# A change to a kernel

A Trainium2 kernel in raw Bass. Each change is traced through the code before it is run; then its result is given, and at the end why.

## The inputs

From the reference program:

~~~python
D_MODEL = 1024
BATCH = 1
SEQ = 256
DEPTH = 2
GRID_W = 64
CTX_LEN = 256
EPS = 1e-6
ROPE_BASE = 10000.0
QBLOCK = 128
N_MOD = 6
MLA_HEADS = 4
MLA_Q_RANK = 256
MLA_KV_RANK = 128
MLA_NOPE = 64
MLA_ROPE = 32
MLA_V = 64
MLA_SCALE = (MLA_NOPE + MLA_ROPE) ** -0.5
SWA_HEADS = 4
SWA_KV_HEADS = 2
SWA_HEAD_DIM = 64
SWA_WINDOW = 128
SWA_SCALE = SWA_HEAD_DIM ** -0.5
DIFF_HEADS = 4
DIFF_QK = 32
DIFF_V = 64
DIFF_SCALE = DIFF_QK ** -0.5
POOL_WINDOWS = (2, 4, 8, 16)
POOL_GROUP = 64
MIX_A = MLA_HEADS * MLA_V
MIX_B = SWA_HEADS * SWA_HEAD_DIM
MIX_C = DIFF_HEADS * DIFF_V
MIX_D = len(POOL_WINDOWS) * POOL_GROUP
D_MIX = MIX_A + MIX_B + MIX_C + MIX_D
IN_SIZES = (MLA_Q_RANK, MLA_KV_RANK, MLA_ROPE,
            SWA_HEADS * SWA_HEAD_DIM, SWA_KV_HEADS * SWA_HEAD_DIM, SWA_KV_HEADS * SWA_HEAD_DIM,
            2 * DIFF_HEADS * DIFF_QK, 2 * DIFF_HEADS * DIFF_QK, DIFF_HEADS * DIFF_V,
            MIX_D)
D_IN = sum(IN_SIZES)
N_EXPERT_GROUPS = 4
D_EXPERT = 512
def setup_inputs(seed: int = 0) -> dict:
    key = jax.random.key(seed)
    ks = jax.random.split(key, 24)
    f32 = jnp.float32
    def nrm(k, shape, scale):
        return jax.random.normal(k, shape, f32) * scale
    return {
        "x": nrm(ks[0], (BATCH, SEQ, D_MODEL), 1.0),
        "c": nrm(ks[1], (BATCH, D_MODEL), 1.0),
        "ctx": nrm(ks[2], (BATCH, CTX_LEN, D_MODEL), 1.0),
        "c_ctx": nrm(ks[3], (D_MODEL,), 1.0),
        "ada_w": nrm(ks[4], (DEPTH, D_MODEL, N_MOD * D_MODEL), 0.5 * D_MODEL ** -0.5),
        "ada_b": nrm(ks[5], (DEPTH, N_MOD * D_MODEL), 0.02),
        "norm_g": 1.0 + nrm(ks[6], (DEPTH, 4, D_MODEL), 0.05),
        "w_in": nrm(ks[7], (DEPTH, D_MODEL, D_IN), D_MODEL ** -0.5),
        "mla_q_gain": 1.0 + nrm(ks[8], (DEPTH, MLA_Q_RANK), 0.05),
        "mla_kv_gain": 1.0 + nrm(ks[9], (DEPTH, MLA_KV_RANK), 0.05),
        "mla_w_uq": nrm(ks[10], (DEPTH, MLA_Q_RANK, MLA_HEADS * (MLA_NOPE + MLA_ROPE)), MLA_Q_RANK ** -0.5),
        "mla_w_ukv": nrm(ks[11], (DEPTH, MLA_KV_RANK, MLA_HEADS * (MLA_NOPE + MLA_V)), MLA_KV_RANK ** -0.5),
        "swa_sink": nrm(ks[12], (DEPTH, SWA_HEADS), 0.5),
        "diff_lambda": nrm(ks[13], (DEPTH, 4, DIFF_QK), 0.1),
        "diff_subln": 1.0 + nrm(ks[14], (DEPTH, DIFF_V), 0.05),
        "pool_w": nrm(ks[15], (DEPTH, len(POOL_WINDOWS), POOL_GROUP, POOL_GROUP), POOL_GROUP ** -0.5),
        "pool_scale": 1.0 + nrm(ks[16], (DEPTH, MIX_D), 0.1),
        "w_out": nrm(ks[17], (DEPTH, D_MIX, D_MODEL), D_MIX ** -0.5),
        "router_gw": nrm(ks[18], (DEPTH, D_MODEL, N_EXPERT_GROUPS), D_MODEL ** -0.5),
        "router_gb": nrm(ks[19], (DEPTH, N_EXPERT_GROUPS), 0.01),
        "router_ew": nrm(ks[20], (DEPTH, D_MODEL, N_EXPERTS), D_MODEL ** -0.5),
        "router_eb": nrm(ks[21], (DEPTH, N_EXPERTS), 0.01),
        "exp_w_gu": nrm(ks[22], (DEPTH, N_EXPERTS, D_MODEL, 2 * D_EXPERT), D_MODEL ** -0.5),
        "exp_w_down": nrm(ks[23], (DEPTH, N_EXPERTS, D_EXPERT, D_MODEL), D_EXPERT ** -0.5),
    }
def setup_inputs(seed=0):
    import zlib
    import numpy as np
    out = dict(_drawn_inputs(seed))
    spreads = {}
    factors = {'mla_kv_gain': 8.0,
     'swa_sink': 64.0,
     'router_gb': 3.499,
     'diff_subln': 5.161,
     'router_eb': 5.585}
    for name, (base, spread) in spreads.items():
        noise = np.random.default_rng([zlib.crc32(name.encode()), seed]).standard_normal(out[name].shape)
        drawn = base * np.exp(spread * noise) if base else spread * noise
        out[name] = jnp.asarray(drawn.astype(out[name].dtype))
    for name, factor in factors.items():
        out[name] = (out[name] * factor).astype(out[name].dtype)
    return out
~~~

## The kernel

This version passes the check below. Parts that the changes do not touch are left out, as marked.

~~~python
import concourse.bass as bass
from concourse import mybir
from contextlib import ExitStack
import numpy as np
F32 = mybir.dt.float32
BF16 = mybir.dt.bfloat16
I32 = mybir.dt.int32
ALU = mybir.AluOpType
ACT = mybir.ActivationFunctionType
AX = mybir.AxisListType
ds = bass.ds
P = 128
D = 1024
KD = D // P
SEQ = 256
NTOK = 512
# ... lines 17 to 19 left out
HEADS = 4
# ... lines 21 to 28 left out
BLK = 32
MORE = NTOK // BLK - 1
QUADS = P // BLK
# ... lines 32 to 108 left out
    def mark(self, family, *keys, by=1):
        self.count[family] = self.count.get(family, 0) + by
        for key in keys:
            assert key not in self.where, key
            self.where[key] = (family, self.count[family])
        return self.sem(family), by
# ... lines 115 to 123 left out
def hybrid_block(nc, A, out, known=None):
    ctx = ExitStack()
    with ctx:
        M = Marks(nc, ctx, known)
        mark, at, sem = M.mark, M.at, M.sem
        def sb(name, shape, dt=F32):
            return ctx.enter_context(nc.sbuf_tensor(name, shape, dt))
# ... lines 131 to 133 left out
        y_rows = scratch("y_rows", (BLK * (MAXBLK + 1), D))
# ... lines 135 to 139 left out
        x_tok = sb("x_tok", [P, 4, D])
# ... lines 141 to 145 left out
        def part(region, lo, n, s=None, **kw):
            a = region[:, lo:lo + n]
            return a.rearrange(s, **kw) if s else a
# ... lines 149 to 155 stand in the diff
                    ("va", 4 * 256, "p (t c) -> p t c", dict(t=4)), ("bk", NTOK, None, {}),
                    ("bq", 2 * SEQ, "p (j t) -> p j t", dict(j=2)), ("bqz", 4 * n, "p (h t) -> p h t", dict(h=4)),
                    ("bv", 4 * P, "p (t c) -> p t c", dict(t=4)), ("dk", 2 * NTOK, "p (h t) -> p h t", dict(h=2)),
# ... lines 159 to 161 left out
        extra = sb("extra", [P, 4 * D])
        dg_last = part(extra, 0, 2 * SEQ)
        up = [part(extra, 512 + j * 2 * PADW, 2 * PADW, "p (a t) -> p a t", a=2) for j in range(2)]
        w_uq = part(extra, 1664, 768, "p (j n) -> p j n", j=2)
        w_ukv = part(extra, 2432, 512)
        w_pool = part(extra, 2944, 2 * P, "p (j n) -> p j n", j=2)
# ... lines 168 to 174 stand in the diff
            for name, width, s, kw in attention_places(n):
                if n == SEQ and name == "dk":
                    o = 8 * D
# ... lines 178 to 193 left out
        h_scaled = [part(R1, i * D, D) for i in range(2)]
        amp2_row, gate1_row = part(R1, 2 * D, D), part(R1, 3 * D, D)
# ... lines 196 to 198 left out
        lat = sb("lat", [P, 4 * NTOK])
        cq = part(lat, 0, 2 * NTOK, "p (j t) -> p j t", j=2)
        ckv = part(lat, 2 * NTOK, NTOK)
# ... lines 202 to 207 stand in the diff
        om = [part(lat, i * 4 * 256, 4 * 256, "p (q c) -> p q c", q=4) for i in range(2)]
        probT = [part(r, o + i * NTOK, NTOK, "p (k q) -> p k q", k=4) for r, o in ((R1, 4 * NTOK), (lat, 2 * NTOK)) for i in range(2)]
        pab = part(spare_w, NTOK, 4 * PADW)
        pa, pb = (part(spare_w, NTOK + i * 2 * PADW, 2 * PADW, "p (j t) -> p j t", j=2) for i in range(2))
        h_out = pab[:, 0:D]
        o = NTOK + 4 * PADW
        sq = [part(spare_w, o + i * NTOK, NTOK) for i in range(2)]
        shift2_row = part(spare_w, o, 2 * NTOK)
# ... lines 216 to 250 left out
        rs = sb("rs", [P, 40, 4])
# ... lines 252 to 258 left out
        place_hot = part(lat, 0, 8 * BLK, "p (i s) -> p i s", i=8)
        hot0 = part(lat, 2 * NTOK, 4 * BLK, "p (t s) -> p t s", t=4)
        block_id = part(lat, 3 * NTOK, 8 * COLS, "p (i b) -> p i b", i=8)
        h_last = [x_tok[:, 2 + tt, :] for tt in range(2)]
        place_last, place_token, place_weight, hot_parts = (part(lat, o, 4 * BLK, "p (i s) -> p i s", i=4) for o in (896, 1664, 1792, 1920))
        block_last = part(lat, 1152, 4 * COLS, "p (i b) -> p i b", i=4)
        hot = part(lat, 1024, 2 * BLK, "p (t s) -> p t s", t=2)
# ... lines 266 to 273 left out
        psum = ctx.enter_context(nc.psum_tensor("psum", [P, 8, 512], F32))
        RING, B_SUM, B_ADA = range(6), 6, 7
        B_ROWS, B_GU, B_TABLE, B_Y, B_OUT = 0, 1, 2, 3, range(4, 8)
# ... lines 277 to 320 left out
        for L in range(DEPTH):
# ... lines 322 to 364 left out
        def _(pe):
# ... lines 366 to 648 left out
            def turn_out(L, tt):
                for half in range(2):
                    pe.wait_ge(*at("x", L, 1, tt, half))
                    t = take("xt", L, tt, half, banks=spare())
                    for i in range(4):
                        k = 4 * half + i
                        mm = nc.tensor.transpose(t[:, i * P:(i + 1) * P], x_tok[:, tt, k * P:(k + 1) * P], ident)
# ... lines 656 to 681 left out
            def route(L):
# ... lines 683 to 686 left out
                nc.tensor.matmul(t[:, 0:n], C("before"), chosen[:, 0:n], start=True, stop=False)
# ... lines 688 to 692 left out
                for i in range(nt):
                    for a in range(QUADS):
                        mm = nc.tensor.matmul(t[BLK * a:BLK * a + BLK, 0:4], hot0[:, i, :], ones[:, 0:4],
# ... lines 696 to 699 left out
                for i in range(2 * nt):
                    for a in range(QUADS):
                        mm = nc.tensor.matmul(t[BLK * a:BLK * a + BLK, 0:COLS], place_hot[:, i, :], block_id[:, i, :],
                                              start=(i == 0), stop=(i == 2 * nt - 1), skip_group_check=True)
                mm.then_inc(*mark(S, ("filled", "st", L)))
            def select(g):
                pe.wait_ge(sem("hot_ready"), g + 1)
                if not isinstance(g, int):
                    pe.sem_inc(sem("pe_hold"), 1)
                for tt in range(2):
                    moving = h_last[tt].rearrange("p (k a r) -> p a k r", k=KD, a=QUADS)
                    for a in range(QUADS):
                        mm = nc.tensor.matmul(psum[BLK * a:BLK * a + BLK, B_ROWS, 0:256], hot[:, tt, :], moving[:, a, :, :],
                                              start=(tt == 0), stop=(tt == 1), skip_group_check=True)
                mm.then_inc(sem("selected"), 1)
            def route_last():
                L, S, nt = 1, "pe_route1", 2
                for bank in (B_ROWS, B_GU, B_Y, *B_OUT):
                    if bank in last_read:
# ... lines 719 to 723 left out
                nc.tensor.matmul(t[:, 0:n], C("before"), chosen[:, 0:n], start=True, stop=False)
# ... lines 725 to 727 left out
                for tt in range(nt):
                    pe.wait_ge(*at("h_tile", L, tt))
                select(0)
            def slot_tables():
                L, S = 1, "pe_route1"
                for job, key, places_ in ((("st", L), ("slot_hot", L), place_token), (("wt", L), ("place_weight", L), place_weight)):
                    pe.wait_ge(*at(*key))
                    t = take(*job, banks=(B_TABLE,))
                    for i in range(4):
                        for a in range(QUADS):
                            mm = nc.tensor.matmul(t[BLK * a:BLK * a + BLK, 0:COLS], places_[:, i, :], block_last[:, i, :],
                                                  start=(i == 0), stop=(i == 3), skip_group_check=True)
                    mm.then_inc(*mark(S, ("filled", *job)))
            def experts_last():
                L = 1
                gu_ps, y_ps = psum[:, B_GU, :], psum[:, B_Y, :]
                x_ready, act_ready, actT_ready = sem(f"x_ready{L}"), sem(f"act_ready{L}"), sem(f"actT_ready{L}")
                gu_done, y_done, y_copied = sem(f"gu_done{L}"), sem(f"y_done{L}"), sem(f"y_copied{L}")
                def gate_up(g, place, landed=None, in_extra=False):
                    pe.wait_ge(act_ready, g + 1)
                    pe.sem_inc(sem("pe_hold"), 1)
                    pe.wait_ge(x_ready, g + 1)
                    for k in range(KD):
                        w = w_extra if in_extra and k < 4 else w_gu[place][k // 4]
                        if landed is not None and k % 4 == 0:
# ... lines 753 to 759 stand in the diff
                    mm.then_inc(gu_done, 1)
                def down(done, place):
# ... lines 762 to 764 left out
                    for b in range(4):
                        for j in range(QUADS):
                            mm = nc.tensor.matmul(y_ps[BLK * j:BLK * j + BLK, 0:256], actT[:, b, :], w_dn[place][:, b, j * 256:(j + 1) * 256],
                                                  start=(b == 0), stop=(b == 3), skip_group_check=True)
                    mm.then_inc(y_done, 1)
                def add_rows(count):
# ... lines 771 to 773 left out
                    for tt in range(2):
                        for j in range(QUADS):
                            mm = nc.tensor.matmul(psum[:, B_OUT[j], tt * 256:(tt + 1) * 256], hot_weight[BLK * j:BLK * j + BLK, tt * P:(tt + 1) * P],
                                                  y_sb[0][BLK * j:BLK * j + BLK, :], start=False, stop=True, skip_group_check=True)
# ... lines 778 to 811 left out
            def experts(L):
                for bank in (1, 3):
                    pe.wait_ge(*at(*last_read[bank]))
                gu_ps, y_ps = psum[:, 1, :], psum[:, 3, :]
                x_ready, act_ready, actT_ready = sem(f"x_ready{L}"), sem(f"act_ready{L}"), sem(f"actT_ready{L}")
                gu_done, y_done, y_copied = sem(f"gu_done{L}"), sem(f"y_done{L}"), sem(f"y_copied{L}")
                def gate_up(g, place, landed=None, in_extra=False):
                    pe.wait_ge(act_ready, g + 1)
                    pe.sem_inc(sem("pe_hold"), 1)
                    pe.wait_ge(x_ready, g + 1)
                    for k in range(KD):
                        w = w_extra if in_extra and k < 4 else w_gu[place][k // 4]
                        if landed is not None and k % 4 == 0:
# ... lines 825 to 831 stand in the diff
                    mm.then_inc(gu_done, 1)
                def down(g, place):
                    pe.wait_ge(y_copied, g + 1)
                    pe.sem_inc(sem("pe_hold"), 1)
                    pe.wait_ge(actT_ready, g + 1)
                    for b in range(4):
                        for j in range(QUADS):
                            mm = nc.tensor.matmul(y_ps[BLK * j:BLK * j + BLK, 0:256], actT[:, b, :], w_dn[place][:, b, j * 256:(j + 1) * 256],
# ... lines 840 to 913 left out
        def small_weights(eng, L, S):
            for j in range(2):
                src = A["mla_w_uq"][L].rearrange("(j p) (h c) -> p j h c", p=P, h=HEADS)[:, j, :, :]
                for at_col, lo, hi in ((0, 0, MLA_NOPE), (2 * P, MLA_NOPE, MLA_QK)):
                    dst = w_uq[:, j, at_col:at_col + HEADS * (hi - lo)].rearrange("p (h c) -> p h c", h=HEADS)
                    eng.dma_start(dst, src[:, :, lo:hi]).then_inc(*mark(S, by=16))
            eng.dma_start(w_ukv[:, :], A["mla_w_ukv"][L]).then_inc(*mark(S, by=16))
            eng.dma_start(w_rt[:, :, 0:4], A["router_gw"][L].rearrange("(k p) n -> p k n", p=P)).then_inc(*mark(S, by=16))
            eng.dma_start(w_rt[:, :, 4:20], A["router_ew"][L].rearrange("(k p) n -> p k n", p=P)).then_inc(*mark(S, by=16))
# ... lines 923 to 936 left out
        def _(act):
# ... lines 938 to 953 left out
            def norm_stats(L, tt, junk):
                S = f"act_norm{L}"
                a(junk, x_tok[:, tt, :], ACT.Square, accum_out=rs[:, 26, tt:tt + 1]).then_inc(*mark(S, ("x_sq", L, tt)))
                act.wait_ge(*at("x_sq", L, tt))
                a(rs[:, 28, tt:tt + 1], rs[:, 26, tt:tt + 1], ACT.Ln, scale=1.0 / D, bias=C("eps")).then_inc(*mark(S, ("x_ln", L, tt)))
                act.wait_ge(*at("x_ln", L, tt))
                a(rs[:, 29, tt:tt + 1], rs[:, 28, tt:tt + 1], ACT.Exp, scale=-0.5).then_inc(*mark(S, ("x_rstd", L, tt)))
# ... lines 961 to 982 left out
            def copy(S, dst, job, n=NTOK, lo=0, hi=P, scale=1.0, keys=()):
                src = read(act, *job)[lo:hi, 0:n]
                a(dst, src, ACT.Copy, scale=scale).then_inc(*mark(S, ("read", *job), *keys))
            def project(L):
# ... lines 987 to 989 left out
                if L:
                    act.wait_ge(*at("h_tile", 0, 3))
# ... lines 992 to 1034 left out
            def latent_projections(L):
# ... lines 1036 to 1052 left out
                for name, dst, src in (("kr", kas[L], [kr[64:96, :]] * HEADS), ("qr", qas[L], [qr[MLA_ROPE * h:MLA_ROPE * (h + 1), 0:SEQ] for h in range(HEADS)])):
                    act.wait_ge(*at("roped", L, name))
                    for h in range(HEADS):
                        a(dst[64:96, h, 0:src[h].shape[1]], src[h], ACT.Copy).then_inc(*mark(S, (name + "_out", L, h)))
# ... lines 1057 to 1144 left out
            def route(L):
# ... lines 1146 to 1149 left out
                a(rs[:, 7, 0:nt], rs[:, 6, 0:nt], ACT.Exp).then_inc(*mark(S, ("top_exp", L)))
            def experts(L):
                gu_done, silu_ready = sem(f"gu_done{L}"), sem(f"silu_ready{L}")
                y_done, y_copied = sem(f"y_done{L}"), sem(f"y_copied{L}")
                def silu(g):
                    act.wait_ge(gu_done, g + 1)
                    a(silu_g, psum[:, 1, 0:P], ACT.Silu).then_inc(silu_ready, 1)
                def y_out(n, par):
                    act.wait_ge(y_done, n)
                    act.wait_ge(sem(f"y_stored{par}{L}"), ((n + 1) >> 1) * (16 * QUADS))
                    a(y_sb[par], psum[:, 3, 0:256], ACT.Copy).then_inc(y_copied, 1)
# ... lines 1161 to 1166 left out
                for par in range(2):
                    act.sem_inc(sem(f"y_stored{par}{L}"), 16 * QUADS)
# ... lines 1169 to 1181 left out
            def experts_last():
# ... lines 1183 to 1185 left out
                def silu(g):
                    act.wait_ge(gu_done, g + 1)
                    a(silu_g, psum[:, B_GU, 0:P], ACT.Silu).then_inc(silu_ready, 1)
                def y_out(n):
                    act.wait_ge(y_done, n)
                    act.wait_ge(sem("rows_added"), n)
                    a(y_sb[0], psum[:, B_Y, 0:256], ACT.Copy).then_inc(y_copied, 1)
                act.wait_ge(*at("hot_zero"))
                act.wait_ge(sem("banks_free"), 1)
                a(psum[:, 4:8, :].rearrange("p b c -> p (b c)"), hot_weight[:, 0:1].to_broadcast([P, 2048]), ACT.Copy).then_inc(*mark("act_zero", ("banks_zero",)))
# ... lines 1196 to 1206 left out
            def combine_last():
# ... lines 1208 to 1213 left out
                a(rs[:, 21, 0:2], rs[:, 20, 0:2], ACT.Ln, scale=1.0 / D, bias=C("eps")).then_inc(*mark(S, ("y_ln", L)))
                act.wait_ge(*at("y_ln", L))
                a(rs[:, 22, 0:2], rs[:, 21, 0:2], ACT.Exp, scale=-0.5).then_inc(*mark(S, ("y_rstd", L)))
            def combine(L):
                S, nt = f"act_comb{L}", tiles(L)
                def y_stats(tt):
                    act.wait_ge(*at("y_sum", L, tt))
                    a(yb[tt], ya[tt], ACT.Square, accum_out=rs[:, 20, tt:tt + 1]).then_inc(*mark(S, ("y_sq", L, tt)))
                    act.wait_ge(*at("y_sq", L, tt))
                    a(rs[:, 21, tt:tt + 1], rs[:, 20, tt:tt + 1], ACT.Ln, scale=1.0 / D, bias=C("eps")).then_inc(*mark(S, ("y_ln", L, tt)))
                    act.wait_ge(*at("y_ln", L, tt))
                    a(rs[:, 22, tt:tt + 1], rs[:, 21, tt:tt + 1], ACT.Exp, scale=-0.5).then_inc(*mark(S, ("y_rstd", L, tt)))
# ... lines 1226 to 1234 left out
            with nc.allow_non_contiguous_dma(reason="small vectors"):
                act.dma_start(c_sb[:, 0, :], A["c"].rearrange("o (p k) -> p (o k)", p=P)).then_inc(*mark("dma_c", by=16))
                act.dma_start(c_sb[:, 1, :], A["c_ctx"].rearrange("(p k) -> p k", p=P)).then_inc(*mark("dma_c", ("c",), by=16))
                lo, hi = CST["soon"]
                act.dma_start(cst[:, lo:hi], A["constants"][:, lo:hi]).then_inc(*mark("dma_soon", ("soon",), by=16))
# ... lines 1240 to 1247 left out
            def rest_of_loads():
                with nc.allow_non_contiguous_dma(reason="small vectors"):
                    _, lo = CST["soon"]
                    act.wait_ge(*at("staged", item_no[("in", 0, 0)]))
                    act.dma_start(cst[:, lo:], A["constants"][:, lo:CST["loaded"][1]]).then_inc(*mark("dma_const", ("const",), by=16))
                    small_weights(act, 0, "dma_small0")
                    for L in range(DEPTH):
                        for dst, src in ((rt_b[:, L, 0:4], A["router_gb"][L]), (rt_b[:, L, 4:20], A["router_eb"][L]),
# ... lines 1256 to 1258 left out
                            act.dma_start(dst, src.partition_broadcast(P)).then_inc(*mark("dma_rows", by=16))
# ... lines 1260 to 1293 left out
        def _(v):
            tt_, ts, stt = nc.vector.tensor_tensor, nc.vector.tensor_scalar, nc.vector.scalar_tensor_tensor
            red = nc.vector.tensor_reduce
            def ada_rows(S, L, r):
# ... lines 1298 to 1303 left out
                nc.vector.tensor_copy(ada_sb[:, :], psum[:, B_ADA, :]).then_inc(*mark(S, ("ada_sb", L, r)))
# ... lines 1305 to 1317 left out
            def ada_columns(S, L, r):
                t = read(v, "adaT", L, r).rearrange("p (q g c) -> p q g c", q=4, g=4)
                for q in range(4):
                    dst = mod[L][:, r * 16:(r + 1) * 16, :].rearrange("p (g q) s -> p q g s", q=4)[:, q, :, :]
# ... lines 1322 to 1327 left out
                if r == 0:
                    stt(amp[L][:, 0, :, :], mod[L][:, 8:16, :], 1.0, gains(0), ALU.add, ALU.mult).then_inc(*mark(S, ("amp", L, 0)))
                elif r == 1:
                    tt_(amp[L][:, 1, :, :], mod[L][:, 16:24, :], gains(1), ALU.mult).then_inc(*mark(S, ("amp", L, 1)))
                else:
                    tt_(amp[L][:, 3, :, :], mod[L][:, 40:48, :], gains(3), ALU.mult)
                    stt(amp[L][:, 2, :, :], mod[L][:, 32:40, :], 1.0, gains(2), ALU.add, ALU.mult).then_inc(*mark(S, ("amp", L, 2)))
            roped = []
            def rope(S, L, name):
# ... lines 1337 to 1348 left out
                else:
                    tt_(x, rope_c[i][lo:hi, :], rope_s[i][lo:hi, :], ALU.add).then_inc(*mark(S, ("roped", L, name)))
            def latents(L):
# ... lines 1352 to 1357 left out
                stt(ckv, ckv, vecT[:, 68 + L:69 + L], rstd[:, :], ALU.mult, ALU.mult).then_inc(*mark(S, ("ckvn", L)))
# ... lines 1359 to 1379 left out
            def mix(L):
# ... lines 1381 to 1398 left out
                def weigh(u):
# ... lines 1400 to 1403 left out
                    if kind == "swa":
                        v.wait_ge(*at("sink", L, u))
                        tt_(s_[:, 2:3], s_[:, 2:3], s_[:, 4:5], ALU.add).then_inc(*mark(S, ("denom", L, u)))
                        v.wait_ge(*at("denom", L, u))
                    if kind == "diff":
                        nc.vector.reciprocal(s_[:, 5:6], s_[:, 3:4]).then_inc(*mark(S, ("r1", L, u)))
                        v.wait_ge(*at("r1", L, u))
                        stt(s_[:, 6:7], s_[:, 2:3], s_[:, 5:6], neg_lam[:, L:L + 1], ALU.mult, ALU.mult).then_inc(*mark(S, ("c1", L, u)))
# ... lines 1412 to 1452 left out
            def diff_sums(L, q):
# ... lines 1454 to 1460 left out
                red(dstat[:, q, 0:4], tmp.rearrange("p (h c) -> p h c", h=HEADS), AX.X, ALU.add).then_inc(*mark(S, ("dsum", L, q)))
# ... lines 1462 to 1468 left out
            def add_out(L):
                S, n = f"v_out{L}", tiles(L)
                def update(tt):
                    v.wait_ge(*at("gate1_row", L, tt // 2))
                    v.wait_ge(*at(("o", L, tt), "rstd"))
                    if tt >= 2:
                        v.wait_ge(*at("h_tile", L, tt - 2))
                    for half in range(2):
                        c = slice(half * 512, half * 512 + 512)
                        t = h_scaled[tt % 2][:, c]
                        stt(t, read(v, "ot", L, tt, half), rs[:, 17, tt:tt + 1], gate1_row[:, c], ALU.mult, ALU.mult)\
                            .then_inc(*mark(S, ("read", "ot", L, tt, half)))
                        v.wait_ge(*at("read", "ot", L, tt, half))
                        tt_(x_tok[:, tt, c], x_tok[:, tt, c], t, ALU.add).then_inc(*mark(S, ("x", L, 1, tt, half)))
                def evict(tt):
                    src = read(v, "xt", L, tt, 1).rearrange("p (k t) -> p k t", k=4)
                    nc.vector.tensor_copy(hT[:, 4:8, tt * P:(tt + 1) * P], src).then_inc(*mark(S, ("read", "xt", L, tt, 1), ("xT", L, tt, 1)))
                def scale(tt):
# ... lines 1487 to 1493 stand in the diff
                    v.wait_ge(*at(("x2", L, tt), "rstd"))
                    dst = lg[:, 0:20 * n].rearrange("p (g t j) -> p g t j", g=5, t=n)[:, :, tt, :]
                    stt(dst, read(v, "lg", L, tt)[:, 0:20].rearrange("p (g j) -> p g j", g=5), rs[:, 36, tt:tt + 1],
                        rt_c[:, tt // 2, :].rearrange("p (g j) -> p g j", g=5), ALU.mult, ALU.add)\
                        .then_inc(*mark(S, ("read", "lg", L, tt)))
                def rank_tile(tt):
# ... lines 1500 to 1509 left out
                    tt_(over_t, over_t, tied_t, ALU.add).then_inc(*mark(S, ("ahead", L, tt)))
                    v.wait_ge(*at("ahead", L, tt))
                    red(rank[:, 0:20 * n].rearrange("p (g t j) -> p g t j", g=5, t=n)[:, :, tt, :],
                        over_t.rearrange("p (g j i) -> p g j i", g=5, i=4), AX.X, ALU.add).then_inc(*mark(S, ("rank", L, tt)))
# ... lines 1514 to 1525 left out
            def x_turn(L, par):
                nc.vector.transpose(xgT[:, :, :].rearrange("p k s -> p (k s)"), xg[par]).then_inc(sem(f"x_ready{L}"), 1)
            def route(L):
# ... lines 1529 to 1540 left out
                step(nc.vector.tensor_tensor_scan(prefix[:, 0:ne], C(f"within{L}"), chosen[:, 0:ne], 0.0, ALU.mult, ALU.add),
# ... lines 1542 to 1544 left out
                if L == 0:
                    tt_(rs[:, 38, 0:nt], C(f"token{L}")[:, 0:nt], chosen[:, 0:nt], ALU.mult).then_inc(*mark(S, ("token0", L)))
# ... lines 1547 to 1572 left out
                if L:
                    v.sem_inc(sem("hot_ready"), 1)
                    v.sem_inc(sem(f"act_ready{L}"), 1)
# ... lines 1576 to 1580 left out
                if L == 0:
                    first = read(v, "s0", L)
                    ts(slot_col[:, 0:1], first[:, 0:1], C("quad"), None, ALU.add).then_inc(*mark(S, ("read", "s0", L), ("slot0", L)))
# ... lines 1584 to 1595 left out
                tt_(in_block[:, 0:n2, :], spos_f[:, 0, 0:n2].unsqueeze(2).to_broadcast([P, n2, BLK]),
                    C("count")[:, 0:BLK].unsqueeze(1).to_broadcast([P, n2, BLK]), ALU.is_equal).then_inc(*mark(S, ("place_hot", L)))
# ... lines 1598 to 1600 left out
                tt_(in_token[:, 0:n2, :], in_block[:, 0:n2, :], C(f"token{L}").unsqueeze(2).to_broadcast([P, n2, BLK]), ALU.mult)\
# ... lines 1602 to 1605 left out
                for off, src in ((T_NB, nb32[:, 1:17]), (T_START, start32[:, 0:16]), (T_CUM, start32[:, 1:17]), (T_TOTAL, start32[:, 16:17])):
                    ins = ts(tabs[L][:, off:off + src.shape[1]], src, 1.0 / BLK, None, ALU.mult)
                step(ins, ("tab", L))
                if L == 0:
                    t = read(v, "st", L)
                    ts(slots[:, :], t[:, 0:COLS], C("quad"), None, ALU.add).then_inc(*mark(S, ("read", "st", L), ("slots", L)))
                    v.wait_ge(sem(f"gathered0{L}"), 16)
                    x_turn(L, 0)
                    v.sem_inc(sem(f"act_ready{L}"), 1)
                    weights_head()
                v.wait_ge(*at("g_exp", L))
                step(red(s1(3), r4[:, 1, 0:nt, :], AX.X, ALU.add))
                step(nc.vector.reciprocal(s1(4), s1(3)))
                v.wait_ge(*at("top_exp", L))
                step(ts(s1(5), s1(7), 1.0, None, ALU.add))
# ... lines 1621 to 1623 left out
                if L:
                    step(tt_(place_weight.rearrange("p (w t) s -> p w t s", w=2), place_last.rearrange("p (w t) s -> p w t s", w=2),
                             rs[:, 9:11, 0:nt].unsqueeze(3).to_broadcast([P, 2, nt, BLK]), ALU.mult), ("place_weight", L))
                    for which, job in enumerate(("st", "wt")):
                        nc.vector.tensor_copy(slot_table[:, :, which], read(v, job, L)[:, 0:COLS]).then_inc(*mark(S, ("read", job, L)))
            def rows_turn(count):
# ... lines 1630 to 1632 left out
                nc.vector.transpose(xgT[:, :, :].rearrange("p k s -> p (k s)"), psum[:, B_ROWS, 0:256]).then_inc(sem("x_ready1"), 1)
            def hot_rows(g):
                in_g = block_last[:, :, ds(g, 1)].to_broadcast([P, 4, BLK])
                tt_(hot_parts, place_last, in_g, ALU.mult).then_inc(sem("hot_parts"), 1)
                v.wait_ge(sem("hot_parts"), g)
                tt_(hot, hot_parts[:, 0:2, :], hot_parts[:, 2:4, :], ALU.add).then_inc(sem("hot_ready"), 1)
            def experts_last():
                L = 1
                gu_done, silu_ready = sem(f"gu_done{L}"), sem(f"silu_ready{L}")
                act_ready, actT_ready, y_done = sem(f"act_ready{L}"), sem(f"actT_ready{L}"), sem(f"y_done{L}")
# ... lines 1643 to 1645 left out
                    nc.vector.tensor_copy(slot_now.unsqueeze(1), slot_table[:, ds(n - 1, 1), :]).then_inc(sem("slot_now"), 1)
                    v.wait_ge(sem("slot_now"), n)
                    ts(hot_weight, C("tokens"), slot_now[:, 0:1], slot_now[:, 1:2], ALU.is_equal, ALU.mult).then_inc(sem("hot_weighted"), 1)
# ... lines 1649 to 1655 stand in the diff
                        v.sem_inc(sem("v_hold"), 1)
                    v.wait_ge(act_ready, g + 2)
                    nc.vector.transpose(actT[:, :, :].rearrange("p b s -> p (b s)"), act_rows).then_inc(actT_ready, 1)
# ... lines 1659 to 1667 left out
            def combine_last():
# ... lines 1669 to 1671 left out
                for tt in range(2):
                    dst = ya[tt].rearrange("p (j c) -> p j c", j=4)
                    stt(dst, psum[:, 4:8, tt * 256:(tt + 1) * 256], rs[:, 22, tt:tt + 1], gate3_row[0].rearrange("p (j c) -> p j c", j=4),
                        ALU.mult, ALU.mult).then_inc(*mark(S, ("y_norm", L, tt)))
                v.wait_ge(*at("y_norm", L, 1))
                tt_(ya[1], ya[1], x_tok[:, 1, :], ALU.add).then_inc(*mark(S, ("x", L, 2, 1)))
            def experts(L):
                x_ready, gu_done, silu_ready = sem(f"x_ready{L}"), sem(f"gu_done{L}"), sem(f"silu_ready{L}")
                act_ready, actT_ready, y_done = sem(f"act_ready{L}"), sem(f"actT_ready{L}"), sem(f"y_done{L}")
                def block(g, par):
                    v.wait_ge(sem(f"gathered{1 - par}{L}"), ((g + 1) >> 1) * 16 + 16)
                    v.sem_inc(sem("v_hold"), 1)
# ... lines 1684 to 1690 stand in the diff
                    v.wait_ge(act_ready, g + 2)
                    nc.vector.transpose(actT[:, :, :].rearrange("p b s -> p (b s)"), act_rows).then_inc(actT_ready, 1)
                    v.wait_ge(actT_ready, g + 1)
# ... lines 1694 to 1700 left out
                nc.vector.memset(rs[:, 31, 0:1], 0.0).then_inc(*mark(f"v_comb{L}", ("banks_out", L)))
            def combine(L):
                S, nt = f"v_comb{L}", tiles(L)
                def add(tt):
                    v.wait_ge(*at("ya", L, tt))
                    ts(ya[tt], ya[tt], rs[:, 9, tt:tt + 1], None, ALU.mult).then_inc(*mark(S, ("y1", L, tt)))
                    v.wait_ge(*at("y1", L, tt))
                    v.wait_ge(*at("yb", L, tt))
                    stt(ya[tt], yb[tt], rs[:, 10, tt:tt + 1], ya[tt], ALU.mult, ALU.add).then_inc(*mark(S, ("y_sum", L, tt)))
                def add_to_x(tt):
                    v.wait_ge(*at("gate3_row", L, tt // 2))
                    v.wait_ge(*at("y_rstd", L, tt))
                    stt(ya[tt], ya[tt], rs[:, 22, tt:tt + 1], gate3_row[tt // 2], ALU.mult, ALU.mult).then_inc(*mark(S, ("y_norm", L, tt)))
                    v.wait_ge(*at("y_norm", L, tt))
                    dst = x_tok[:, tt, :] if L == 0 else ya[tt]
                    tt_(dst, ya[tt], x_tok[:, tt, :], ALU.add).then_inc(*mark(S, ("x", L, 2, tt)))
                for s in range(nt // 2):
                    pair = (2 * s, 2 * s + 1)
                    for tt in pair:
                        add(tt)
# ... lines 1721 to 1725 left out
            def scale_rows(S, L, tt, dst):
                v.wait_ge(*at("x_rstd", L, tt))
                ts(dst, x_tok[:, tt, :], rs[:, 29, tt:tt + 1], None, ALU.mult).then_inc(*mark(S, ("xs", L, tt)))
            def shared_rows():
# ... lines 1730 to 1739 left out
                red(dls[:, :], dlp[:, :, :, :].rearrange("p l a c -> p (l a) c"), AX.X, ALU.add).then_inc(*mark(S, ("lam_dots",)))
                v.wait_ge(*at("lam_exp"))
                for L in range(DEPTH):
                    ins = stt(neg_lam[:, L:L + 1], dlp[:, L, 1, 0:1], -LAM_INIT[L], dlp[:, L, 0, 0:1], ALU.add, ALU.subtract)
# ... lines 1744 to 1747 left out
            ts(c_t[:, :, :], c_t[:, :, :], 1.0, None, ALU.add).then_inc(*mark(S0, ("c1",)))
# ... lines 1749 to 1790 left out
        def _(g_):
            gt = nc.gpsimd.tensor_tensor
# ... lines 1793 to 1798 left out
            def cosines(L):
                S = f"g_rope{L}"
                order = ["kr", "bk", "bq0", "bq1", "qr", "dq0", "dk0", "dq1", "dk1"]
                for n, name in enumerate(order):
# ... lines 1803 to 1808 left out
                    gt(rope_c[n % 2][lo:hi, :], x, C("cos_" + kind)[lo:hi, :], ALU.mult).then_inc(*mark(S, ("x_cos", L, name)))
            def pooling(L, j):
# ... lines 1811 to 1816 left out
                def widen(dst, src, lo, hi, half, r=0):
                    step(gt(dst[r:, 0:ns, lo:hi], src[r:, 0:ns, lo - half:hi - half], src[r:, 0:ns, lo + half:hi + half], ALU.add))
# ... lines 1819 to 1821 left out
                step(gt(pa[:, 0:ns, 1:PADW], up[j][:, 0:ns, 0:PADW - 1], up[j][:, 0:ns, 1:PADW], ALU.add))
# ... lines 1823 to 1829 left out
                for r, src in ((0, pa), (64, pb)):
                    for s in range(ns):
                        step(gt(d[r:r + 64, s, :], src[r:r + 64, s, 16:16 + SEQ], inv_count[r:r + 64, j, :], ALU.mult))
                step(gt(d[:, 0:ns, :], d[:, 0:ns, :], up[j][:, 0:ns, 16:16 + SEQ], ALU.subtract), ("dg", L, j))
            def vectors(L):
# ... lines 1835 to 1845 left out
                for s in range(2):
                    gt(w_rta[:, s, :, :], w_rt[:, :, :], amp[L][:, 2, :, s].unsqueeze(2).to_broadcast([P, KD, 20]), ALU.mult)
                    ins = gt(w_rtb[:, :, s, :], w_rt[:, :, :], mod[L][:, 24:32, s].unsqueeze(2).to_broadcast([P, KD, 20]), ALU.mult)
# ... lines 1849 to 1852 left out
            def vector_row(L, which, s, dst, key):
                src = vec_out[L].rearrange("(j k) p -> j (k p)", k=KD)[2 * which + s]
                g_.dma_start(dst, src.partition_broadcast(P)).then_inc(*mark(f"dma_{key}{s}", (key, L, s), by=16))
            def route(L):
# ... lines 1857 to 1860 left out
                vector_row(L, ROW_SHIFT2, 0, shift2_row, "shift2_row")
                g_.wait_ge(*at("filled", "o", L, len(units(L)) - 1))
                vector_row(L, ROW_AMP2, 0, amp2_row, "amp2_row")
                for tt in range(nt):
                    g_.wait_ge(*at("h_scaled", L, tt))
                    if tt == 1 and nt > 2:
                        vector_row(L, ROW_GATE1, 1, gate1_row, "gate1_row")
# ... lines 1868 to 1881 stand in the diff
                        vector_row(L, ROW_SHIFT2, 1, shift2_row, "shift2_row")
            def experts_last():
                L = 1
# ... lines 1885 to 1890 left out
                gt(ya[0], ya[0], x_tok[:, 0, :], ALU.add).then_inc(*mark("g_out", ("x", L, 2, 0)))
            def experts(L):
                x_ready, col_ready = sem(f"x_ready{L}"), sem(f"col_ready{L}")
                h_parts = h_rows[L].rearrange("t (a c) -> (t a) c", a=QUADS)
# ... lines 1895 to 1923 left out
                for par in range(2):
                    g_.wait_ge(sem(f"y_stored{par}{L}"), ((total + (1 - par)) >> 1) * (16 * QUADS) + 16 * QUADS)
                g_.sem_inc(sem("hold"), 1)
                g_.wait_ge(*at("banks_out", L))
                for tt in range(q_tokens(L) // P):
                    for which, dst in ((0, ya[tt]), (1, yb[tt])):
                        g_.indirect_dma_start(dst, None, y_rows,
# ... lines 1931 to 1938 left out
            for half in range(2):
                g_.dma_start(y_rows.rearrange("(p n) (h d) -> p n h d", p=P, h=2)[:, :, half, :],
                             A["constants"][:, lo:hi].unsqueeze(1).to_broadcast([P, y_rows.shape[0] // P, D // 2]))\
# ... lines 1942 to 1955 left out
        def _(sp):
            def load(n):
# ... lines 1958 to 1960 left out
                    last = max(i for i in range(n) if buffers[i] == buf)
                    sp.wait_ge(*at("used", last))
                dst = staged(it) if it[0] != "ada" else stage[buf].rearrange("p (k c) -> p k c", k=2)
# ... lines 1964 to 1971 stand in the diff
                src = {"lo": pick(gu)[:, 0:4, :], "hi": pick(gu)[:, 4:8, :], "dn": pick(dn)}[piece]
                sp.dma_start(dst, src).then_inc(sem(f"w_{piece}{place}"), 16)
            sp.dma_start(x_tok[:, 0:2, :], A["x"][0].rearrange("(t p) d -> p t d", p=P)).then_inc(*mark("dma_x0", ("x_rows", 0), by=16))
            sp.dma_start(x_tok[:, 2:4, :], A["ctx"][0].rearrange("(t p) d -> p t d", p=P)).then_inc(*mark("dma_x1", ("x_rows", 1), by=16))
            load(0)
            for L in range(DEPTH):
                lo, hi = (1, n_stage0) if L == 0 else (n_stage0, len(items))
                if L:
# ... lines 1980 to 1983 left out
                    for done in (DONE["hi"], DONE["dn"]):
# ... lines 1985 to 2005 left out
                if L == 0:
                    sp.wait_ge(*at("filled", "s", L, last, 1))
                    load_piece(L, 1, 1, "dn")
                sp.wait_ge(*at("filled", "o", L, last))
                sp.wait_ge(*at("filled", "pool", L, 1))
                load_piece(L, 0, 0, "dn")
                for n in (hi - 2, hi - 1):
                    sp.wait_ge(*at("used", n))
                for piece in (("lo", "dn") if L else ("lo", "hi")):
                    load_piece(L, 1, 1, piece)
                sp.wait_ge(*at("filled", "lg", L, tiles(L) - 1))
                for tt in range(tiles(L)):
                    sp.wait_ge(*at("h_tile" if L else "h_stored", L, tt))
                load_piece(L, 2, 2, "lo")
                if L == 0:
# ... lines 2021 to 2027 stand in the diff
                    cum = sp.value_load(tabs[L][0:1, ds(triple * 3 + (T_CUM - 3 + place), 1)], min_val=1, max_val=MAXBLK)
                    for piece, done in DONE.items():
                        if isinstance(triple, int) and (place, piece) == (0, "lo") and triple < 3:
# ... lines 2031 to 2049 left out
_INS = ['x', 'c', 'ctx', 'c_ctx', 'ada_w', 'ada_b', 'norm_g', 'w_in', 'mla_q_gain', 'mla_kv_gain', 'mla_w_uq',
        'mla_w_ukv', 'swa_sink', 'diff_lambda', 'diff_subln', 'pool_w', 'pool_scale', 'w_out', 'router_gw',
        'router_gb', 'router_ew', 'router_eb', 'exp_w_gu', 'exp_w_down']
# ... lines 2053 to 2069 left out
~~~

## The check

Each version is built for the chip and then run in the instruction-level simulator with its race detector on. The run must end, and the outputs must be finite and agree with the reference within bounds. A version can fail by a data race, a semaphore race, a deadlock, NaN or inf, wrong values, a read of memory that it has not written, or a refusal by the build. The simulator fills memory that was never written with NaN and refuses most reads of bytes that still belong to an earlier tile.

## Change 1, to the kernel above

~~~diff
--- before.py
+++ after.py
@@ -149,7 +149,7 @@
         PIECES = ("lo", "hi", "dn")
         pieces = [{name: part(W[i], n * 4 * D, 4 * D) for n, name in enumerate(PIECES)} for i in range(2)]
         pieces.append({"lo": hT[:, :, :].rearrange("p k t -> p (k t)"), "hi": R1[:, :], "dn": spare_w[:, :]})
-        w_gu = [[w[name].rearrange("p (k c b j r) -> p k j c b r", k=4, c=2, b=4, j=QUADS) for name in PIECES[0:2]] for w in pieces]
+        w_gu = [[w[name].rearrange("p (k c j f) -> p k j c f", k=4, c=2, j=QUADS) for name in PIECES[0:2]] for w in pieces]
         w_dn = [w["dn"].rearrange("p (k n) -> p k n", k=4) for w in pieces]
         def attention_places(n):
             return (("qa", 4 * n, "p (h t) -> p h t", dict(h=4)), ("ka", 4 * NTOK, "p (h t) -> p h t", dict(h=4)),
@@ -168,7 +168,7 @@
         w_rta = part(extra, 3200, 2 * KD * 20, "p (a k c) -> p a k c", a=2, k=KD)
         w_rt = part(extra, 3520, KD * 20, "p (k c) -> p k c", k=KD)
         row_sb = part(extra, 3680, P)
-        w_extra = extra[:, :].rearrange("p (k c b j r) -> p k j c b r", k=4, c=2, b=4, j=QUADS)
+        w_extra = extra[:, :].rearrange("p (k c j f) -> p k j c f", k=4, c=2, j=QUADS)
         places = {name: [] for name, *_ in attention_places(NTOK)}
         for n in (NTOK, SEQ):
             o = 0
@@ -202,6 +202,7 @@
         kr = part(lat, 3 * NTOK, NTOK)
         y_sb = [part(lat, i * 256, 256) for i in range(2)]
         silu_g, act_rows = (part(lat, 512 + i * P, P) for i in range(2))
+        act_by_b = act_rows.rearrange("p (b r) -> p r b", b=4)
         actT = part(lat, 768, P, "p (b s) -> p b s", b=4)
         xg = [part(lat, 896 + i * 256, 256) for i in range(2)]
         xgT = part(lat, 896 + 2 * 256, KD * BLK, "p (k s) -> p k s", k=KD)
@@ -753,7 +754,7 @@
                             pe.wait_ge(sem("w_extra" if in_extra and k < 4 else f"w_{('lo', 'hi')[k // 4]}{place}"), landed[k // 4])
                             pe.sem_inc(sem("pe_hold"), 1)
                         for j in range(QUADS):
-                            mm = nc.tensor.matmul(gu_ps[BLK * j:BLK * j + BLK, 0:256], xgT[:, k, :], w[:, k % 4, j, :, :, :],
+                            mm = nc.tensor.matmul(gu_ps[BLK * j:BLK * j + BLK, 0:256], xgT[:, k, :], w[:, k % 4, j, :, :],
                                                   start=(k == 0), stop=(k == KD - 1), skip_group_check=True)
                         if k == KD // 2 - 1:
                             mm.then_inc(sem(f"lo_done{L}"), 1)
@@ -825,7 +826,7 @@
                             pe.wait_ge(sem("w_extra" if in_extra and k < 4 else f"w_{('lo', 'hi')[k // 4]}{place}"), landed[k // 4])
                             pe.sem_inc(sem("pe_hold"), 1)
                         for j in range(QUADS):
-                            mm = nc.tensor.matmul(gu_ps[BLK * j:BLK * j + BLK, 0:256], xgT[:, k, :], w[:, k % 4, j, :, :, :],
+                            mm = nc.tensor.matmul(gu_ps[BLK * j:BLK * j + BLK, 0:256], xgT[:, k, :], w[:, k % 4, j, :, :],
                                                   start=(k == 0), stop=(k == KD - 1), skip_group_check=True)
                         if k == KD // 2 - 1:
                             mm.then_inc(sem(f"lo_done{L}"), 1)
@@ -1487,7 +1488,11 @@
                     v.wait_ge(*at("amp2_row", L, tt // 2))
                     v.wait_ge(*at(("x2", L, tt), "rstd"))
                     v.wait_ge(*at("x", L, 1, tt, 1))
-                    stt(h_last[tt] if L else h_scaled[tt % 2], x_tok[:, tt, :], rs[:, 36, tt:tt + 1], amp2_row, ALU.mult, ALU.mult)\
+                    dst, x_, amp_ = h_scaled[tt % 2], x_tok[:, tt, :], amp2_row
+                    if L:
+                        dst = h_last[tt].rearrange("p (k c) -> p c k", k=KD)
+                        x_, amp_ = (y.rearrange("p (c k) -> p c k", k=KD) for y in (x_, amp_))
+                    stt(dst, x_, rs[:, 36, tt:tt + 1], amp_, ALU.mult, ALU.mult)\
                         .then_inc(*mark(S, ("h_scaled", L, tt)))
                 def logits(tt):
                     v.wait_ge(*at("read", "rt_c", L))
@@ -1649,7 +1654,7 @@
                 def block(g):
                     v.wait_ge(silu_ready, g + 1)
                     v.sem_inc(sem("v_hold"), 1)
-                    tt_(act_rows, silu_g, psum[:, B_GU, P:2 * P], ALU.mult).then_inc(act_ready, 1)
+                    tt_(act_by_b, silu_g.rearrange("p (r b) -> p r b", b=4), psum[:, B_GU, P:2 * P].rearrange("p (r b) -> p r b", b=4), ALU.mult).then_inc(act_ready, 1)
                     rows_turn(g + 2)
                     if not isinstance(g, int):
                         v.wait_ge(y_done, g)
@@ -1684,7 +1689,7 @@
                     v.wait_ge(gu_done, g + 1)
                     x_turn(L, 1 - par)
                     v.wait_ge(silu_ready, g + 1)
-                    tt_(act_rows, silu_g, psum[:, 1, P:2 * P], ALU.mult).then_inc(act_ready, 1)
+                    tt_(act_by_b, silu_g.rearrange("p (r b) -> p r b", b=4), psum[:, 1, P:2 * P].rearrange("p (r b) -> p r b", b=4), ALU.mult).then_inc(act_ready, 1)
                     if not isinstance(g, int) or g:
                         v.wait_ge(y_done, g)
                         v.sem_inc(sem("v_hold"), 1)
@@ -1868,14 +1873,15 @@
                         vector_row(L, ROW_AMP2, 1, amp2_row, "amp2_row")
                     if L:
                         g_.wait_ge(*at("shift2_row", L, 0))
-                        gt(h_last[tt], h_last[tt], shift2_row, ALU.add).then_inc(*mark(S, ("h_tile", L, tt)))
+                        h_ = h_last[tt].rearrange("p (k c) -> p k c", k=KD)
+                        gt(h_, h_, shift2_row.rearrange("p (c k) -> p k c", k=KD), ALU.add).then_inc(*mark(S, ("h_tile", L, tt)))
                         continue
                     if tt:
                         g_.wait_ge(*at("h_stored", L, tt - 1))
                     g_.wait_ge(*at("shift2_row", L, tt // 2))
-                    dst = h_out.rearrange("p (a k r) -> p k a r", a=QUADS, k=KD)
-                    gt(dst, h_scaled[tt % 2].rearrange("p (k a r) -> p k a r", k=KD, a=QUADS),
-                       shift2_row.rearrange("p (k a r) -> p k a r", k=KD, a=QUADS), ALU.add).then_inc(*mark(S, ("h_tile", L, tt)))
+                    dst = h_out.rearrange("p (a k r) -> p a r k", a=QUADS, k=KD)
+                    gt(dst, h_scaled[tt % 2].rearrange("p (a r k) -> p a r k", k=KD, a=QUADS),
+                       shift2_row.rearrange("p (a r k) -> p a r k", k=KD, a=QUADS), ALU.add).then_inc(*mark(S, ("h_tile", L, tt)))
                     g_.wait_ge(*at("h_tile", L, tt))
                     g_.dma_start(h_rows[L][tt * P:(tt + 1) * P, :], h_out).then_inc(*mark(f"dma_h{tt}", ("h_stored", L, tt), by=16))
                     if tt == 1 and nt > 2:
@@ -1964,8 +1970,8 @@
                 sp.dma_start(dst, stage_source(it)).then_inc(*mark(f"dma_stage{buf}", ("staged", n), by=16))
             DONE = {"lo": "lo_done", "hi": "gu_done", "dn": "y_done"}
             def load_piece(L, e, place, piece):
-                gu = A["exp_w_gu"][L].rearrange("e (k p) n -> e p k n", p=P)
-                dn = A["exp_w_down"][L].rearrange("e (k p) n -> e p k n", p=P)
+                gu = A["exp_w_gu"][L].rearrange("e (p k) n -> e p k n", p=P)
+                dn = A["exp_w_down"][L].rearrange("e (p k) n -> e p k n", p=P)
                 def pick(x):
                     return x[e] if isinstance(e, int) else x[ds(e, 1), :, :, :].squeeze(0)
                 dst = pieces[place][piece].rearrange("p (k n) -> p k n", k=4)
@@ -2021,7 +2027,7 @@
                     sp.wait_ge(sem(f"gathered0{L}"), 16)
                 load_piece(L, 2, 2, "hi")
                 load_piece(L, 2, 2, "dn")
-                first_half = A["exp_w_gu"][L].rearrange("e (k p) n -> e p k n", p=P)[3][:, 0:4, :]
+                first_half = A["exp_w_gu"][L].rearrange("e (p k) n -> e p k n", p=P)[3][:, 0:4, :]
                 sp.dma_start(extra[:, :].rearrange("p (k n) -> p k n", k=4), first_half).then_inc(sem("w_extra"), 16)
                 sp.wait_ge(*at("tab", L))
                 def next_expert(triple, place):
~~~

### Trace

1. The diff, in order.
 - `w_gu` and `w_extra`: view of the 1024 gate/up columns changes from `(c b j r)` to `(c j f)`, with f = 128.
 - `act_by_b`: new view of `act_rows` (lat columns 640 to 767).
 - Both `gate_up` bodies: moving operand has one index fewer; the banks B_GU and 1 are unchanged.
 - `scale`: layer 1 writes `h_last` permuted; layer 0 keeps its form.
 - Both `block` bodies: the product writes `act_by_b` from viewed inputs.
 - GpSimd `route`: the shift add in layer 1 and the `h_out` layout in layer 0.
 - `load_piece` and `first_half`: DRAM rows split `(p k)` instead of `(k p)`.
 - No wait, increment, tile or bank is added or removed.

2. What the old code contracts. `xg` has 4 quadrants a of 32 slots and 256 columns (k r). The 32x32 block transpose gives `xgT[32a+r, k, s]` = column 32k+r of slot s in quadrant a. Old layer 0 filled `h_out` at (a k r) from d = 128k+32a+r, so partition p of step k held d = 128k+p, matching weights split `(k p)`. The new split `e (p k) n` with p=128 gives 1024/128 = 8 steps and d = 8p+k. So `xgT[p, k]` now has to hold d = 8p+k.

3. Layer 0 rows. `dst = h_out.rearrange("p (a k r) -> p a r k"...)` is position 256a+32k+r. The source `(a r k)` is position 256a+8r+k. With a=0, r=0, k=0: 0 to 0. Middle, a=1, r=5, k=3: position 256+96+5=357 receives d=256+40+3=299; p=37 and 8·37+3=299. Last, a=3, r=31, k=7: 1023 to 1023. `h_scaled` in layer 0 is written by `stt(dst, x_, ..., amp_)` with dst, x_ and amp_ all plain, so in d order. `shift2_row` comes from `vec_out[L].rearrange("(j k) p -> j (k p)"...)`, also d order, and takes the same `(a r k)` view. All three operands have shape [128, 4, 32, 8], three free dims as before. The store `h_rows[L][tt * P:(tt + 1) * P, :]` and the gather view `t (a c)` need no change, because each quadrant chunk is still 256 columns.

4. Layer 1 rows. `dst = h_last[tt].rearrange("p (k c) -> p c k", k=KD)` is position 128k+c; the inputs `(c k)` are 8c+k. So position 128k+c holds d=8c+k. The add uses `h_` as `(k c)` and shift as `(c k) -> p k c`: position 128k+c gets shift[8c+k]. Same element. `select` reads `moving = h_last[tt].rearrange("p (k a r) -> p a k r")`: position 128k+32a+r, whose c is 32a+r=p, so it carries d=8p+k into psum quadrant a, column 32k+r. `rows_turn` transposes that to `xgT[p, k]`. For k=3, p=37: position 421 holds 299, equal to layer 0.

5. Can the permuted `stt` clobber its own input? A step mismatch matters when dst and source overlap. `h_last = [x_tok[:, 2 + tt, :] ...]` while the source is `x_tok[:, tt, :]`, tt 0 and 1 in layer 1: disjoint tiles. The GpSimd add is in place, but in and out use the identical view `h_`, so each element is read and written at one address.

6. Does another reader expect `h_last` in d order? The printed router path turns `x_tok[:, tt, ...]` in `turn_out` and folds amp2 into `w_rta`, so it does not read h. The residual adds read `x_tok[:, 0, :]` and `x_tok[:, 1, :]`. Besides the in-place GpSimd add, the only printed reader is `select`.

7. Gate/up columns. The piece holds 4 rows of 1024 columns, 4096 per partition; `(k c j f)` with 4, 2, 4 leaves f=128. `w[:, k % 4, j, :, :]` is [128, 2, 128], 256 moving columns for an output `0:256`. Quadrant j, column 128c+f gets hidden 128j+f. Columns 0:128 are gate, 128:256 up, as `silu` (`0:P`) and the product (`P:2 * P`) expect. Operand rank falls from three free dims to two. The moving bytes are contiguous runs of 128, and the output of 256 fp32 fits one 2 KiB bank.

8. Activation order. `act_by_b` is [128, 32, 4] at position 32b+r; the inputs `(r b)` are 4r+b. Thus `act_rows[32b+r]` holds f=4r+b. First: 0 to 0. Middle, r=5, b=2: position 69 takes f=22. Last: 127 to 127. After the transpose, `actT[32j+r, b, s]` carries hidden 128j+4r+b = 4(32j+r)+b = 4p+b. The new down split `(p k)` of 512 rows by p=128 has k=4 and hidden 4p+k; `w_dn[place][:, b, ...]` pairs with `actT[:, b, :]`. The two agree. Had only one of them moved, the result would be wrong values.

9. Legality of the product. One input is `silu_g` in SBUF, the other PSUM: the Trainium skill's PSUM page permits at most one PSUM tensor input for VectorE. The PSUM read has an fp32 step of 4 and then 1, inside one bank; dim 0 stays the 128 partitions. Neither input overlaps the output: `silu_g` is lat 512:640, `act_rows` 640:768. Write coverage is 32·4=128, the full old range, so the transpose meets no unwritten column.

10. Do the waits still cover the bytes? The products still increment `act_ready`, and the transpose still waits `v.wait_ge(act_ready, g + 2)`. `scale` keeps its three waits and marks `h_scaled`, on which GpSimd waits `at("h_scaled", L, tt)`; `h_tile` then guards `select(0)`. Every footprint is a permutation of the former one, so ordering is unaltered.

11. DMA. `pick(gu)[:, 0:4, :]` is now 4 adjacent rows per partition, 8p to 8p+3; `hi` is 8p+4 to 8p+7. Destination `p (k n)` remains [128, 4, 1024]. Steps k<4 use lo and k>=4 hi through `w_gu[place][k // 4]`. `first_half` for expert 3 uses the same split into `extra`, read through `w_extra` with the new column view, so that expert does not mix conventions. The increment stays 16. Runs become longer, hence not more descriptors.

12. Names: `dst`, `x_`, `amp_` are local to `scale`; the tuple in the generator is evaluated before rebinding. `act_by_b` is defined right after `act_rows`. The rest of `next_expert` is left out; its printed loader `load_piece` is changed.

13. Weighing. Both contractions are permuted consistently on rows and weights, in both layers and for the extra buffer. The riskiest new access is the strided product into `act_by_b`, closed by 128j+4r+b = 4p+b against `"e (p k) n -> e p k n"` for `dn`. Only fp32 summation order changes, and the router does not use these rows. A pass is forecast.

Verdict before the run: it passes the check (chance of passing: 93 in 100).

### Result

The version passed the check. It also gave the right result on a Trainium2 chip.

## Why change 1 passed

A near version was refused by the build:

~~~text
AssertionError: scalar_tensor_tensor: out lowers to [[4096, 128], [256, 4], [1, 32], [32, 8]], which has 3 free dimensions of more than one element; the compiler back end takes at most two besides the partition dimension (contiguous dimensions merge: slice or rearrange the operand so that they do, or issue one scalar_tensor_tensor per outer index) (the compiler back end: "ScalarTensorTensor instruction requires 2D or 3D inputs")
  line 1294, in hybrid_block: @block.vector
  line 1785, in _: add_out(L)
  line 1520, in add_out: scale(tt)
  line 1493, in scale: stt(dst, by_k(x_tok[:, tt, :]), rs[:, 36, tt:tt + 1], by_k(amp2_row), ALU.mult, ALU.mult)\
~~~

From that version to this one:

~~~diff
--- before.py
+++ after.py
@@ -709,7 +709,7 @@
                     pe.sem_inc(sem("pe_hold"), 1)
                 for tt in range(2):
-                    moving = h_last[tt].rearrange("p (a c) -> p a c", a=QUADS)
+                    moving = h_last[tt].rearrange("p (k a r) -> p a k r", k=KD, a=QUADS)
                     for a in range(QUADS):
-                        mm = nc.tensor.matmul(psum[BLK * a:BLK * a + BLK, B_ROWS, 0:256], hot[:, tt, :], moving[:, a, :],
+                        mm = nc.tensor.matmul(psum[BLK * a:BLK * a + BLK, B_ROWS, 0:256], hot[:, tt, :], moving[:, a, :, :],
                                               start=(tt == 0), stop=(tt == 1), skip_group_check=True)
                 mm.then_inc(sem("selected"), 1)
@@ -1489,7 +1489,9 @@
                     v.wait_ge(*at(("x2", L, tt), "rstd"))
                     v.wait_ge(*at("x", L, 1, tt, 1))
-                    by_k = (lambda x: x.rearrange("p (a r k) -> p a r k", a=QUADS, k=KD)) if L else (lambda x: x)
-                    dst = h_last[tt].rearrange("p (a k r) -> p a r k", a=QUADS, k=KD) if L else h_scaled[tt % 2]
-                    stt(dst, by_k(x_tok[:, tt, :]), rs[:, 36, tt:tt + 1], by_k(amp2_row), ALU.mult, ALU.mult)\
+                    dst, x_, amp_ = h_scaled[tt % 2], x_tok[:, tt, :], amp2_row
+                    if L:
+                        dst = h_last[tt].rearrange("p (k c) -> p c k", k=KD)
+                        x_, amp_ = (y.rearrange("p (c k) -> p c k", k=KD) for y in (x_, amp_))
+                    stt(dst, x_, rs[:, 36, tt:tt + 1], amp_, ALU.mult, ALU.mult)\
                         .then_inc(*mark(S, ("h_scaled", L, tt)))
                 def logits(tt):
@@ -1872,6 +1874,6 @@
                     if L:
                         g_.wait_ge(*at("shift2_row", L, 0))
-                        h_ = h_last[tt].rearrange("p (a k r) -> p a k r", a=QUADS, k=KD)
-                        gt(h_, h_, shift2_row.rearrange("p (a r k) -> p a k r", a=QUADS, k=KD), ALU.add).then_inc(*mark(S, ("h_tile", L, tt)))
+                        h_ = h_last[tt].rearrange("p (k c) -> p k c", k=KD)
+                        gt(h_, h_, shift2_row.rearrange("p (c k) -> p k c", k=KD), ALU.add).then_inc(*mark(S, ("h_tile", L, tt)))
                         continue
                     if tt:
~~~

The easiest place to break was the layer 1 write in `scale`, because `scalar_tensor_tensor` takes at most two free dimensions of more than one element. That rule comes from the build message.

The near version wrote `h_last` as `(a k r) -> p a r k`. Its out lowered to `[256, 4], [1, 32], [32, 8]`. Stepping over r covers 32 elements, not the 256 between quadrants, so a and r cannot merge, and three dimensions remain.

The passing line is `dst = h_last[tt].rearrange("p (k c) -> p c k", k=KD)`. With a and r adjacent as one c, the out has step 1 count 128 and step 128 count 8: two dimensions. The inputs, `(c k)` in order, are contiguous.

The quadrant split moves to `select`, whose `"p (k a r) -> p a k r"` view picks position 128k+32a+r for output column 32k+r. After the transpose, partition p of step k holds d = 8p+k, which matches `"e (p k) n -> e p k n"`. The GpSimd add uses the same `(k c)` order, reading shift element 8c+k. Layer 0 keeps its plain `stt`; its permutation is done in the GpSimd `gt`, which the build accepted with three free dimensions.

The trace in hindsight. The forecast was right. One sentence is too wide: step 10 says that every footprint is a permutation of the former one. The `lo` load used to read DRAM rows 0 to 511 and now reads rows 8p to 8p+3, and each gate/up matmul of quadrant j reads other columns of its piece. Its conclusion stands, because the printed waits guard whole pieces and the weights in DRAM are inputs. Steps 3, 4, 7, 8 and 11 decided the values; recounted, 357 and 421 both carry 299, position 69 takes f=22, and `dn` row 4p+b meets `actT[:, b, :]`.

The gap is legality. Step 4 wrote down the `stt` layout but never counted its free dimensions, and step 9 checked only the product. Step 13 named `act_by_b` as the riskiest access, while the near version's refusal falls on `scale`. The result settles that the two-dimension form builds.

Step 6 rested on printed readers only, and step 12 on a left-out part of `next_expert`; the pass on simulator and chip supports both.

To carry over. When a layout permutation is folded into a `scalar_tensor_tensor`, lower each operand to its steps and counts and merge the contiguous ones: more than two free dimensions are refused by the build. Then check that every reader and the weight split use the same permutation.
